# A change to a kernel

A Trainium2 kernel in raw Bass. Each change is traced through the code before it is run; then its result is given, and at the end why.

## The inputs

From the reference program:

~~~python
D_MODEL = 1024
BATCH = 1
SEQ = 1024
DEPTH = 1
DEC_BATCH = 8
DEC_SEQ = 4
PAST_LEN = 4096
PAGE_SIZE = 128
D_MIX = D_MODEL
HG_WIDTH = D_MIX // 2
HG_HEADS = 4
HG_DK = HG_WIDTH // HG_HEADS
HG_DV = HG_DK
HG_CHUNK = 64
NSA_WIDTH = D_MIX - HG_WIDTH
NSA_HEADS = 8
NSA_DK = NSA_WIDTH // NSA_HEADS
NSA_KV_HEADS = 2
NSA_GROUP = NSA_HEADS // NSA_KV_HEADS
CMP_STRIDE = 16
CMP_BLOCK = 32
CMP_PARTS = CMP_BLOCK // CMP_STRIDE
CMP_HIDDEN = 4 * NSA_DK
SLC_BLOCK = 64
SLC_TOPK = 16
WINDOW = 512
WIN_QBLOCK = 128
SLC_QBLOCK = 16
N_KV_SLOTS = 4
D_FF = 2816
CONV_W = 3
EPS = 1e-6
COL_KV = N_KV_SLOTS * NSA_KV_HEADS * NSA_DK
COL_WIN = 2 * NSA_KV_HEADS * NSA_DK
COL_GATE = 3 * NSA_HEADS
SPLITS = (HG_WIDTH, HG_WIDTH, HG_WIDTH, HG_WIDTH, NSA_WIDTH, COL_KV, COL_WIN, COL_GATE)
D_IN = 4 * HG_WIDTH + NSA_WIDTH + COL_KV + COL_WIN + COL_GATE
kernel_name = "hgrn2_nsa_convffn_hybrid_step"
_drawn_inputs = setup_inputs
def setup_inputs(seed: int = 0) -> dict:
    key = jax.random.key(seed)
    ks = jax.random.split(key, 24)
    f32 = jnp.float32
    nrm = lambda k, shape, scale=1.0: scale * jax.random.normal(k, shape, f32)
    n_pages = PAST_LEN // PAGE_SIZE
    n_used = DEC_BATCH * n_pages
    n_pool = n_used + n_used // 4
    win_len = min(WINDOW, PAST_LEN)
    page_table = jax.random.permutation(ks[3], n_pool)[:n_used].reshape(DEC_BATCH, n_pages).astype(jnp.int32)
    return {
        "x_prompt": nrm(ks[0], (BATCH, SEQ, D_MODEL)),
        "x_sample": nrm(ks[1], (DEC_BATCH, DEC_SEQ, D_MODEL)),
        "cache_nsa_kv": nrm(ks[2], (DEPTH, n_pool, PAGE_SIZE, N_KV_SLOTS, NSA_KV_HEADS, NSA_DK)),
        "cache_win_kv": nrm(ks[4], (DEPTH, DEC_BATCH, win_len, 2, NSA_KV_HEADS, NSA_DK)),
        "state_hgrn": nrm(ks[5], (DEPTH, DEC_BATCH, HG_HEADS, HG_DK, HG_DV), 0.3),
        "state_ffn_conv": nrm(ks[6], (DEPTH, DEC_BATCH, CONV_W - 1, D_FF)),
        "page_table": page_table,
        "norm1": 1.0 + nrm(ks[7], (DEPTH, D_MODEL), 0.05),
        "w_in": nrm(ks[8], (DEPTH, D_MODEL, D_IN), D_MODEL ** -0.5),
        "hg_lb_logits": nrm(ks[9], (DEPTH + 1, HG_WIDTH)),
        "hg_norm": 1.0 + nrm(ks[10], (DEPTH, HG_WIDTH), 0.05),
        "cmp_pe": nrm(ks[11], (DEPTH, 2, CMP_PARTS, CMP_STRIDE, NSA_DK), 0.5),
        "cmp_w1": nrm(ks[12], (DEPTH, 2, CMP_PARTS, CMP_STRIDE, NSA_DK, CMP_HIDDEN), (CMP_BLOCK * NSA_DK) ** -0.5),
        "cmp_w2": nrm(ks[13], (DEPTH, 2, CMP_HIDDEN, NSA_DK), CMP_HIDDEN ** -0.5),
        "w_out": nrm(ks[14], (DEPTH, D_MIX, D_MODEL), D_MIX ** -0.5),
        "norm2": 1.0 + nrm(ks[15], (DEPTH, D_MODEL), 0.05),
        "w_gate": nrm(ks[16], (DEPTH, D_MODEL, D_FF), D_MODEL ** -0.5),
        "w_val": nrm(ks[17], (DEPTH, D_MODEL, D_FF), D_MODEL ** -0.5),
        "conv_w": nrm(ks[18], (DEPTH, CONV_W, D_FF), CONV_W ** -0.5),
        "conv_b": nrm(ks[19], (DEPTH, D_FF), 0.02),
        "w_down": nrm(ks[20], (DEPTH, D_FF, D_MODEL), D_FF ** -0.5),
        "norm_f": 1.0 + nrm(ks[21], (D_MODEL,), 0.05),
    }
def setup_inputs(seed=0):
    import zlib
    import numpy as np
    out = dict(_drawn_inputs(seed))
    spreads = {}
    factors = {'conv_b': 5.743}
    for name, (base, spread) in spreads.items():
        noise = np.random.default_rng([zlib.crc32(name.encode()), seed]).standard_normal(out[name].shape)
        drawn = base * np.exp(spread * noise) if base else spread * noise
        out[name] = jnp.asarray(drawn.astype(out[name].dtype))
    for name, factor in factors.items():
        out[name] = (out[name] * factor).astype(out[name].dtype)
    return out
~~~

## The kernel

This version passes the check below. Parts that the changes do not touch are left out, as marked.

~~~python
from contextlib import ExitStack
import concourse.bass as bass
from concourse import mybir
F32 = mybir.dt.float32
F32R = mybir.dt.float32r
I32 = mybir.dt.int32
U32 = mybir.dt.uint32
ALU = mybir.AluOpType
ACT = mybir.ActivationFunctionType
AX = mybir.AxisListType
P = 128
D = 1024
KD = D // P
T = 1024
DB, DS = 8, 4
DT = DB * DS
TOK = T + DT
NT = T // P + 1
# ... lines 19 to 26 left out
FF = 2816
QW = D // 4
PW = 352
# ... lines 30 to 39 left out
class Steps:
    def __init__(self, eng, sem, base=0):
        self.eng, self.sem, self.base, self.n = eng, sem, base, 0
    def __call__(self, ins):
        self.n += 1
        ins.then_inc(self.sem, 1)
        self.eng.wait_ge(self.sem, self.base + self.n)
# ... lines 47 to 52 left out
    at = np.arange(P + DT)
# ... lines 54 to 74 left out
def project_in(nc, io, keep, scratch, consts_sb):
# ... lines 76 to 97 left out
    with ExitStack() as ctx:
        sb = lambda name, shape, dt=F32: ctx.enter_context(nc.sbuf_tensor(name, shape, dt))
        sem = lambda name: counted(ctx.enter_context(nc.semaphore(name)), consts_sb["used"][1])
# ... lines 101 to 128 left out
        xt_ready, low_added, w1H_ready = sem("p1_xt_ready"), sem("p1_low_added"), sem("p1_w1H_ready")
# ... lines 130 to 139 left out
        kept = [sem("p1_kept_dve"), sem("p1_kept_act")]
# ... lines 141 to 146 left out
        def rows(t):
            return P if t < NT - 1 else DT
        def evacuate(eng, u, kind, g, a, n0, nw, copy, gate=None, lows=None):
# ... lines 150 to 392 left out
        def _(pe):
# ... lines 394 to 404 left out
            def unit(u):
# ... lines 406 to 411 left out
                if u >= 8:
                    pe.wait_ge(kept[on_act[u - 8]], nth[u - 8])
# ... lines 414 to 438 left out
def prompt_attention(nc, io, keep, scratch, consts_sb):
# ... lines 440 to 442 left out
    NQ = T // P
# ... lines 444 to 490 left out
    with ExitStack() as ctx:
        sb = lambda name, shape, dt=F32: ctx.enter_context(nc.sbuf_tensor("a4_" + name, shape, dt))
        sem = lambda name: ctx.enter_context(nc.semaphore("p4_" + name))
# ... lines 494 to 537 left out
        def _(sp):
# ... lines 539 to 554 left out
            for a in range(NG * NQ):
# ... lines 556 to 563 left out
                if a == NQ + 4:
                    sp.wait_ge(qL_ready, R)
                    for t in range(2):
                        sp.wait_ge(oT_out[t], 16 * (NQ // 2 + 1))
                        rows = slice(t * P, t * P + P)
                        done = consts_sb["soft"][f"p5_front_in{t}"]
                        sp.dma_start(keep["o_front"][:, t, 0:HGW], scratch["o_mix"][rows, 0:HGW]).then_inc(done, 16)
                        sp.dma_start(keep["o_front"][:, t, HGW:D].rearrange("p (k c) -> p k c", k=4),
                                     scratch["o_T"][:, rows].rearrange("(k p) c -> p k c", p=P)).then_inc(done, 16)
                        sp.dma_start(keep["x_front"][:, t], io["x_prompt"][0, rows, :]).then_inc(done, 16)
            for i in range(2):
                sp.wait_ge(oT_out[i], 16 * (NG * NQ // 2))
# ... lines 576 to 661 left out
        def _(dve):
            forget(dve, consts_sb["used"][7])
            for e in range(4):
                dve.wait_ge(kH_ready, e + 1)
                at = (slice(None), e // 2, slice(512 * (e % 2), 512 * (e % 2) + 512))
                nc.vector.scalar_tensor_tensor(KT[1][:, 1][at], pt[e % 3][:].rearrange("p b c -> p (b c)"), SCALE, KT[1][:, 0][at].bitcast(F32),
                                               ALU.mult, ALU.subtract).then_inc(kL_ready, 1)
# ... lines 669 to 680 left out
            def maximum(u, b):
                s = ps[(u.fill0 + b) % 2]
                dve.wait_ge(s_ready, u.fill0 + b + 1)
                if u.kind == CMP:
# ... lines 685 to 688 left out
                    nc.vector.tensor_tensor(Pc[u.g][:, 2 * b:2 * b + 2].rearrange("p r t n -> p (r t) n"), s3,
                                            m.unsqueeze(2).to_broadcast([P, 2 * NQ, CB]), ALU.subtract).then_inc(cs_ready, 1)
# ... lines 691 to 714 left out
            def rest_of(u, k):
# ... lines 716 to 719 left out
                nc.vector.tensor_tensor(lo, src, hi.bitcast(F32), ALU.subtract).then_inc(l_ready, 1)
# ... lines 721 to 748 left out
        def _(pe):
# ... lines 750 to 800 left out
            def values(u, k):
                G = u.group0 + k
                a = u.g * NQ + u.qt
                out = acc[:]
                pe.wait_ge(l_ready, G + 1)
                if u.kind == SLC and k == 0:
                    if a == NQ:
                        pe.wait_ge(vL_ready, 2)
                    if a >= 1:
                        pe.wait_ge(half_ready, a)
                done = u.kind == WND and k == u.groups - 1
                if u.pair and done:
                    nc.tensor.matmul(out, VC[:, 0, u.g, :], PcH[:], start=False, stop=False)
                    last = nc.tensor.matmul(out, VC[:, 0, u.g, :], PcL[:], start=False, stop=True)
                else:
                    v = V2[u.g][:, u.kind - 1, u.blocks[k], :]
                    nc.tensor.matmul(out, v, PTH[:, G % 3, :], start=(u.kind == SLC and k == 0), stop=False)
                    last = nc.tensor.matmul(out, v, PTL[:, G % 3, :], start=False, stop=False)
                last.then_inc(pv_ready, 1)
                if done and not u.pair:
                    nc.tensor.matmul(out, VC[:, 1, u.g, :], PcH[:], start=False, stop=False)
                    nc.tensor.matmul(out, VC[:, 1, u.g, :], PcL[:], start=False, stop=True).then_inc(pv_ready, 1)
# ... lines 823 to 843 left out
def project_out(nc, io, keep, scratch, consts_sb):
    ident, hf = consts_sb["ident"], keep["hf"]
    with ExitStack() as ctx:
        sb = lambda name, shape: ctx.enter_context(nc.sbuf_tensor("a5_" + name, shape, F32))
        sem = lambda name: ctx.enter_context(nc.semaphore("p5_" + name))
# ... lines 849 to 857 left out
        py = [ctx.enter_context(nc.psum_tensor(f"py{i}", [P, 512], F32)) for i in range(4)]
# ... lines 859 to 862 left out
        g2_in, x1_out = sem("g2_in"), [soft["p5_x1_out0"], soft["p5_x1_out1"]]
        o_in = [sem(f"o_in{i}") for i in range(3)]
# ... lines 865 to 871 stand in the diff
        NF = FF // P
        conv = keep["conv_rows"]
# ... lines 874 to 907 left out
        def _(pool):
# ... lines 909 to 916 left out
            for t in range(NT):
                r = rows_of(t)
                pool.wait_ge(x1_ready, 2 * t + 2)
# ... lines 920 to 925 stand in the diff
        def _(act):
# ... lines 927 to 944 left out
            for t in range(NT):
# ... lines 946 to 961 left out
                if t == 5:
                    act.wait_ge(hT_kept, 10)
# ... lines 964 to 974 stand in the diff
            def rest_of_w(k):
                dve.wait_ge(wH_ready, k + 1)
                nc.vector.tensor_tensor(wL5[:, k], w5[k // 4][:, k % 4], wH5[:, k].bitcast(F32), ALU.subtract).then_inc(wL_ready, 1)
            def rest_of_o(t):
                r = rows_of(t)
                for h in range(2):
                    dve.wait_ge(oT_kept, 2 * t + h + 1)
                    low = oL[:, t % 2, 4 * h:4 * h + 4, 0:r] if t < NT - 1 else oH[:, t % 2, 4 * h:4 * h + 4, r:2 * r]
                    nc.vector.tensor_tensor(low, to[h][:, :, 0:r] if h == 0 or t == NT - 1 else o_T(t),
                                            oH[:, t % 2, 4 * h:4 * h + 4, 0:r].bitcast(F32), ALU.subtract).then_inc(oL_ready, 1)
# ... lines 985 to 994 left out
            def keep_hT(t):
                r = rows_of(t)
                for h in range(2):
                    dve.wait_ge(hT_ready, 2 * t + h + 1)
                    for c in range(2):
                        a, b = max(t * P, 528 * c), min(t * P + r, 528 * c + 528)
                        if a < b:
                            last = nc.vector.tensor_tensor(hf[:, c, 4 * h:4 * h + 4, a - 528 * c:b - 528 * c], th[h][:, :, a - t * P:b - t * P],
                                                           g2[:, 4 * h:4 * h + 4].unsqueeze(2).to_broadcast([P, 4, b - a]), ALU.mult)
# ... lines 1004 to 1011 stand in the diff
            for k in range(1, KD):
                rest_of_w(k)
            dve.wait_ge(g2_in, 16)
            for t in range(NT):
# ... lines 1016 to 1029 left out
                norm(t)
                if t >= 1:
# ... lines 1032 to 1046 stand in the diff
                return [(r, oH, wH5, k == 0, False), (r, oH, wL5, False, False), (r, oL, wH5, False, k == KD - 1)]
            if k == 0:
# ... lines 1049 to 1099 left out
M1, M6, M2, M7, M5, M4, M3 = range(7)
def feed_forward(nc, io, keep, scratch, consts_sb):
    ident = consts_sb["ident"]
    NF = FF // P
    HW = TOK // 4
# ... lines 1105 to 1107 left out
    NQ = D // QW
    NGR = NF // 2
    UNITS = NP * NQ
    PIECES = UNITS * NGR
    RING = 4
# ... lines 1113 to 1121 left out
    done_at = {x: n + 1 for n, x in enumerate(order)}
# ... lines 1123 to 1126 left out
    index = {m: n for n, m in enumerate(mats)}
    gate = lambda q: q % 2 == 0
    by_act = [x for x in order if x[1] in (M1, M6, M7) or (x[1] == M4 and gate(x[0]))]
# ... lines 1130 to 1144 stand in the diff
    for q in range(1, LAST, 2):
        pool_order += [(q, r, c) for r in (M2, M5, M3) for c in range(2)]
    pool_order += [(LAST, r, c) for c in range(2) for r in (M2, M5, M3)]
    multiplied_at = {x: n + 1 for n, x in enumerate(pool_order)}
    sums_order = [(q, r) for q in range(NF) for r in (M5, M6, M7, M3)]
    s_at = {x: n + 1 for n, x in enumerate(sums_order)}
    with ExitStack() as ctx:
        sb = lambda name, shape, dt=F32: ctx.enter_context(nc.sbuf_tensor("a6_" + name, shape, dt))
        sem = lambda name: ctx.enter_context(nc.semaphore("p6_" + name))
        U, C, cw = keep["U"], keep["C"], keep["cw"]
        tails = sb("tails", [P, NF, 2 * DB + 2])
        ss, ms, rt = sb("ss", [P, NT, NQ]), sb("ms", [P, NT]), sb("rt", [P, NT])
        with ExitStack() as views:
            view = lambda name, shape, dt=F32: views.enter_context(nc.sbuf_tensor("a6_" + name, shape, dt))
            aH02 = view("aH02", [P, NF, PW], F32R)
            view("behind_aH02", [P, 704])
            with ExitStack() as same:
                aT1 = same.enter_context(nc.sbuf_tensor("a6_aT1", [P, NF, PW], F32))
            aL1 = view("aL1", [P, NF, PW], F32R)
            aH1 = view("aH1", [P, NF, PW], F32R)
            small_tail = view("tail_tok", [2 * DB + 2, FF])
        b0c = sb("b0c", [P, 2, 2, 4, HW], F32R)
# ... lines 1167 to 1173 stand in the diff
        bset.update({(0, M4): b0c[:, 0], (0, M3): b0c[:, 1]})
        bset.update({(1, m): b1[:, m] for m in range(7)})
        BH, BL = (lambda c, m: bset[c, m][:, 0]), (lambda c, m: bset[c, m][:, 1])
        WH, WL = (lambda n: ring[n % SLOTS][:, 0]), (lambda n: ring[n % SLOTS][:, 1])
        aT = [keep["aT02"], aT1, keep["aT02"]]
        aL = [keep["aL02"], aL1, keep["aL02"]]
        aH = [aH02, aH1, aH02]
        wdraw, wdH, wdL = keep["raw"][:].rearrange("p k n -> p (k n)"), keep["wdH"], keep["wdL"]
# ... lines 1182 to 1187 stand in the diff
        w_used, ss_clear = sem("w_used"), sem("ss_clear")
        soft = consts_sb["soft"]
        wu_in = [soft[f"p6_wu_in{a}"] for a in range(2)]
        wd_in = [soft[f"p6_wd_in{i}"] for i in range(RING)]
        front_ready = [sem(f"front_in{j}") for j in range(NGR)]
        a_in = [None, soft["p6_a_in1"], soft["p6_a_in2"]]
# ... lines 1194 to 1204 left out
        def out_bank(q, r, c):
            if r in (M1, M6, M7, M4):
                return bank[(0, 6)[q % 2] + c][:, 0:HW]
            return bank[(2 if r == M2 else 4) + c][:, 0:HW]
        def part_of_w(q, r):
            k, side = {M1: (0, 0), M2: (1, 0), M4: (1, 1), M7: (0, 1), M3: (1, 0)}[r]
# ... lines 1211 to 1213 left out
        def b_source(c, m):
            k, side = {M1: (0, 0), M5: (0, 0), M6: (0, 0), M7: (0, 1), M2: (1, 0), M4: (1, 0), M3: (1, 1)}[m]
            return quarter(c, k, side)
# ... lines 1217 to 1221 left out
        def released(eng, i):
            n, g = i // NGR, i % NGR
            if g < NGR - 1:
                eng.wait_ge(w_used, (NGR - 1) * n + g + 1)
# ... lines 1226 to 1229 left out
        def next_pair(n, g):
            return (n // NQ + 1, NEXT[n % NQ, g]) if n // NQ + 1 < NP and (n % NQ, g) in NEXT else None
        prompt = lambda u, s: u[:, s:s + T]
        sample = lambda u, s: u[:, 2 + T:].rearrange("p (b t) -> p b t", b=DB)[:, :, s:s + DS]
        left = lambda c: slice(2 * HW * c, 2 * HW * c + HW)
        right = lambda c: slice(2 * HW * c + HW, 2 * HW * c + 2 * HW)
        all_split = lambda q: max(index[q, r] for r in range(7)) + 1
        @block.sync
        def _(sp):
# ... lines 1239 to 1245 stand in the diff
                sp.dma_start(raw[q % 2][:], w_up[q % 2][:, :, 2 * P * i:2 * P * i + 2 * P]).then_inc(wu_in[q % 2], 16)
            def pair_out(i, j, c=None):
                q = 2 * i + 1
                e = 1 if c is None else c
                sp.wait_ge(multiplied, multiplied_at[q, M5 if j else M3, e])
                if j:
                    sp.wait_ge(added, added_at[q, M4, e])
                at = slice(0, TOK) if c is None else slice(2 * HW * c, 2 * HW * c + 2 * HW)
                sp.dma_start(scratch["a_T"][2 * i + j][:, at], C[j][:, at]).then_inc(a_out, 16)
            def piece_in(i):
# ... lines 1256 to 1259 left out
                else:
                    sp.wait_ge(wdL_ready, i - RING + 1)
                sp.dma_start(slot(wdraw, i), w[:, 2 * g:2 * g + 2, c * QW:(c + 1) * QW]).then_inc(wd_in[i % RING], 16)
            def front_in(j):
                sp.dma_start(aT[0][:, 2 * j:2 * j + 2], scratch["a_T"][2 * j:2 * j + 2, :, 0:PW].rearrange("f p t -> p f t")).then_inc(front_ready[j], 16)
            raw_in(1)
            for q in range(1, LAST):
                raw_in(q + 1) if q + 1 <= LAST else None
                if q % 2 == 0:
                    pair_out(q // 2 - 1, 0)
                else:
                    pair_out(q // 2, 1)
            for i in range(RING):
                piece_in(i)
            sp.wait_ge(product, done_at[LAST, M7, 0])
# ... lines 1275 to 1288 stand in the diff
                    t0 = 2 * PW + P * i
                    sp.dma_start(io["y_prompt"][0, t0:t0 + P, :], rows_at(2, i)).then_inc(y_out[2], 16)
                else:
                    t0 = 2 * PW + 2 * P
                    sp.dma_start(io["y_prompt"][0, t0:T, :], keep["y_rows0"][0:T - t0, i]).then_inc(y_out[2], 16)
                    sp.dma_start(io["y_sample"].rearrange("b t d -> (b t) d"), keep["y_rows0"][T - t0:T - t0 + DT, i]).then_inc(y_out[2], 16)
            sp.wait_ge(a_out, 16 * (2 * (NGR - 1) + 4))
            sp.wait_ge(y_out[2], 64)
        @block.gpsimd
        def _(pool):
            def weight_sums(q):
                a = lambda r: part_of_w(q, r)
                if q >= 1:
                    pool.wait_ge(wu_in[q % 2], 16 * (q // 2 + 1))
                    pool.wait_ge(L_ready, index[q - 1, M5] + 1)
                    pool.wait_ge(L_ready, index[q - 1, M6] + 1)
                    pool.wait_ge(s_ready, s_at[q - 1, M3])
                else:
                    pool.wait_ge(wu_in[0], 16)
                nc.gpsimd.tensor_tensor(S[:, 0], a(M7), a(M4), ALU.add).then_inc(s_ready, 1)
                pool.wait_ge(s_ready, s_at[q, M5])
                nc.gpsimd.tensor_tensor(S[:, 1], S[:, 0], a(M1), ALU.subtract).then_inc(s_ready, 1)
                pool.wait_ge(s_ready, s_at[q, M6])
                nc.gpsimd.tensor_tensor(a(M7), a(M1), a(M7), ALU.subtract).then_inc(s_ready, 1)
            def fourth_sum(q):
                pool.wait_ge(L_ready, index[q, M2] + 1)
                pool.wait_ge(s_ready, s_at[q, M6])
                nc.gpsimd.tensor_tensor(part_of_w(q, M3), part_of_w(q, M2), S[:, 1], ALU.subtract).then_inc(s_ready, 1)
            def times_gate(q, r, c):
# ... lines 1318 to 1324 stand in the diff
                    pool.dma_start(rows_at(p, i), scratch["x1"][t0:t0 + n, :]).then_inc(x1_in[p], 16)
            def rows_out(p):
                for i, (c0, n) in enumerate(SUBS):
                    t0 = PW * p + c0
# ... lines 1329 to 1338 stand in the diff
                    for c in range(2):
                        times_gate(q - 1, M3, c)
                if not gate(q):
                    for c in range(2):
                        times_gate(q, M2, c)
                fourth_sum(q + 1)
                if not gate(q):
# ... lines 1346 to 1351 left out
            pool.wait_ge(added, len(by_dve))
            pool.wait_ge(multiplied, len(pool_order))
            rows_in(0)
            pool.wait_ge(a_out, 16 * (2 * (NGR - 1) + 4))
# ... lines 1356 to 1360 left out
            pool.wait_ge(d_ready, NQ)
# ... lines 1362 to 1370 left out
        def _(act):
            def high_of_w(n):
# ... lines 1373 to 1375 left out
                if r in (M1, M2, M4):
                    act.wait_ge(wu_in[q % 2], 16 * (q // 2 + 1))
                else:
# ... lines 1379 to 1386 stand in the diff
                    (high_of_w if what == "w" else high_of_b)(*x)
            def keep_product(q, r, c):
                act.wait_ge(product, done_at[q, r, c])
                if r == M4:
# ... lines 1391 to 1406 stand in the diff
            def high_w(i):
                if i < RING:
                    act.wait_ge(product, done_at[LAST, M5, 0])
                else:
                    released(act, i - RING)
                act.wait_ge(wd_in[i % RING], 16 * (i // RING + 1))
                nc.scalar.copy(wd_slot(wdH, i), slot(wdraw, i)).then_inc(wdH_ready, 1)
            def high_a(p, j):
                if p == 0:
# ... lines 1416 to 1422 stand in the diff
                if n == 0:
                    act.wait_ge(a_out, 16 * (2 * (NGR - 1) + 4))
# ... lines 1425 to 1428 left out
            def tail_rows(q):
                act.wait_ge(t_ready, q + 1)
                if q == 0:
                    act.wait_ge(multiplied, len(pool_order))
                n = min(4, NF - 4 * q)
                nc.scalar.copy(small_tail[:, 512 * q:512 * q + P * n], bank[4 + q % 2][0:18, 0:P * n]).then_inc(t_kept, 1)
            def squares(n):
                p, c = n // NQ, n % NQ
# ... lines 1437 to 1442 left out
            def roots(p):
# ... lines 1444 to 1455 stand in the diff
                    if (r, c) == ((M2, 1) if q < LAST else (M7, 0)):
                        gelu(q // 2, 0)
                if q == LAST and c == 1 and r in (M6, M7, M4):
                    j = (M6, M7, M4).index(r)
# ... lines 1460 to 1481 left out
        def _(dve):
            b, step = Steps(dve, b_step), Steps(dve, c_step)
            def low_of_w(n):
                dve.wait_ge(H_ready, n + 1)
# ... lines 1486 to 1501 stand in the diff
                    (low_of_w if what == "w" else low_of_b)(*x)
            def combine(q, r, c):
                dve.wait_ge(product, done_at[q, r, c])
                z = out_bank(q, r, c)
                if r == M4:
                    dve.wait_ge(g_ready, 2 * (q // 2) + 1)
                    nc.vector.tensor_tensor(C[1][:, left(c)], z, C[1][:, left(c)], ALU.mult).then_inc(added, 1)
                    return
# ... lines 1510 to 1524 stand in the diff
                step(nc.vector.tensor_copy(sample(u, 0)[:, :, 0:2], cw[:, f, 4:20].rearrange("p (b t) -> p b t", b=DB)))
                if i == 0:
                    step(nc.vector.memset(u[:, 0:2], 0.0))
                else:
                    dve.wait_ge(a_out, 16 * (2 * (i - 1) + (1 if j else 2)))
                if j:
                    dve.wait_ge(kept, kept_at[q, M4, 1])
                dve.wait_ge(added, added_at[q, M5 if j else M3, 1])
# ... lines 1533 to 1542 left out
                nc.vector.scalar_tensor_tensor(c_s, sample(u, 2), wj(2), c_s, ALU.mult, ALU.add).then_inc(c_ready, 1)
            def low_w(i):
                dve.wait_ge(wdH_ready, i + 1)
                nc.vector.tensor_tensor(wd_slot(wdL, i), slot(wdraw, i), wd_slot(wdH, i).bitcast(F32), ALU.subtract).then_inc(wdL_ready, 1)
            def low_a(p, j):
                dve.wait_ge(aH_ready, NGR * p + j + 1)
                at = slice(2 * j, 2 * j + 2)
                nc.vector.tensor_tensor(aL[p][:, at], aT[p][:, at], aH[p][:, at].bitcast(F32), ALU.subtract).then_inc(aL_ready, 1)
# ... lines 1551 to 1568 left out
            def finish(p, i):
                n = SUBS[i][1]
                if p == 0 and i == 0:
                    dve.wait_ge(nf_in, 16)
# ... lines 1573 to 1584 stand in the diff
                    conv(q // 2, 0)
                if q == LAST and c == 1 and r in (M6, M7, M4):
                    j = (M6, M7, M4).index(r)
# ... lines 1588 to 1592 left out
            for i in range(2, PIECES):
# ... lines 1594 to 1606 left out
                if n >= NQ and n % NQ == 1 and g < 3:
                    finish(n // NQ - 1, g)
# ... lines 1609 to 1613 left out
        @block.tensor
        def _(pe):
# ... lines 1616 to 1623 stand in the diff
                    pe.wait_ge(added, added_at[q - 1, M2, c])
                if r == M5 and q >= 1:
                    pe.wait_ge(added, added_at[q - 1, M3, c])
                if r in (M6, M7, M4):
                    pe.wait_ge(kept, kept_at[q, {M6: M1, M7: M6, M4: M7}[r], c])
                if r == M3:
                    pe.wait_ge(added, added_at[q, M5, c])
# ... lines 1631 to 1654 left out
            for i in range(PIECES):
# ... lines 1656 to 1658 left out
                if c == 0:
                    pe.wait_ge(aL_ready, NGR * p + g + 1)
                if i == 0:
                    pe.wait_ge(kept, kept_at[LAST - 1, M4, 1])
                if i == NGR:
                    pe.wait_ge(added, len(by_dve))
# ... lines 1665 to 1673 left out
                last.then_inc(w_used if g < NGR - 1 else d_ready, 1)
# ... lines 1675 to 1685 left out
def select(nc, io, keep, scratch, consts_sb):
# ... lines 1687 to 1690 left out
    NB = DB // 2
    ROWTOK = 16
    with ExitStack() as ctx:
        sb = lambda name, shape, dt=F32: ctx.enter_context(nc.sbuf_tensor("a5_" + name, shape, dt))
        sem = lambda name: counted(ctx.enter_context(nc.semaphore("p7_" + name)), consts_sb["used"][7])
# ... lines 1696 to 1737 left out
        NQ = T // P
# ... lines 1739 to 1744 left out
        front_in, blocks_front = consts_sb["soft"]["p7_front_in"], consts_sb["soft"]["p7_blocks_in"]
# ... lines 1746 to 1823 left out
        def _(act):
            act.wait_ge(rs_step, 1)
            nc.scalar.activation(rs[:], rs[:], ACT.Sqrt).then_inc(rs_root, 1)
            act.wait_ge(front_in, 48)
# ... lines 1828 to 2040 left out
        def _(pe):
# ... lines 2042 to 2105 left out
            def values(G, i):
                c = 4 * G + i
                pe.wait_ge(v_in[c % 3], 16 * (c // 3 + 1))
                for t in range(4):
                    for h in range(2):
                        n = 2 * (4 * i + t) + h
                        for b in range(NB):
                            r = slice(32 * b, 32 * b + 32)
                            last = nc.tensor.matmul(po[r, 0:P], PT[:, n, r], V[c % 3][:, b, h, t, :], start=(n == 0), stop=False)
                if i == 3:
                    for b in range(NB):
                        r = slice(32 * b, 32 * b + 32)
                        last = nc.tensor.matmul(po[r, 0:P], PnT[:, 0, r], vn[:, NB * G + b, 0, :], start=False, stop=True)
                last.then_inc(pv_ready, 1)
            def side_values(G):
                pe.wait_ge(pw_kept, G + 1)
                rows = [(b, slice(32 * (b % NB), 32 * (b % NB) + 32)) for b in range(NB * G, NB * G + NB)]
# ... lines 2123 to 2184 left out
def compress_and_scan(nc, io, keep, scratch, consts_sb):
# ... lines 2186 to 2195 left out
    with ExitStack() as ctx:
        sb = lambda name, shape, dt=F32: ctx.enter_context(nc.sbuf_tensor("a3_" + name, shape, dt))
        sem = lambda name: counted(ctx.enter_context(nc.semaphore("p3_" + name)), consts_sb["used"][3])
# ... lines 2199 to 2269 left out
        def rows(u):
            return P if u < DB else NCP
        def split(src, u, k, g, a):
            r = rows(u)
            s4 = src.rearrange("p (h a c) -> p h a c", h=2, a=2)[DK * g:DK * g + DK]
            return s4[:, :, a, :] if u < DB else s4[:, 0, a, 0:r]
# ... lines 2276 to 2362 left out
        def _(sp):
# ... lines 2364 to 2386 left out
            def values(j):
                u, i = j // 4, j % 4
                sp.wait_ge(x_in[j % 3], 32 * (j // 3 + 1))
                sp.dma_start(scratch["v_s"][u // 4, i, :, u % 4], X[j % 3][:, :, :, 384:512]).then_inc(v_out[j % 3], 16)
# ... lines 2391 to 2923 left out
def hybrid_step(nc, io):
    with ExitStack() as ctx:
        sb = lambda name, shape: ctx.enter_context(nc.sbuf_tensor(name, shape, F32))
        scratch = {
            "z_tok": nc.dram_tensor("z_tok", [TOK, 1816], F32).ap(),
            "q_T": nc.dram_tensor("q_T", [64, NH, TOK], F32).ap(),
            "x1": nc.dram_tensor("x1", [TOK, D], F32).ap(),
            "o_T": nc.dram_tensor("o_T", [HGW, T], F32).ap(),
            "o_mix": nc.dram_tensor("o_mix", [TOK, D], F32).ap(),
            "s_x": nc.dram_tensor("s_x", [DB, 8, 32, 512], F32).ap(),
            "v_s": nc.dram_tensor("v_s", [2, 4, P, DB // 2, 2, 4, P], F32).ap(),
            "a_T": nc.dram_tensor("a_T", [FF // P, P, TOK], F32).ap(),
            "hq": nc.dram_tensor("hq", [3, HH, P, TOK], F32).ap(),
            "kvc": nc.dram_tensor("kvc", [DB, P, 512], F32).ap(),
# ... lines 2938 to 2944 left out
        consts["soft"] = {n: ctx.enter_context(nc.semaphore(n)) for n in (
# ... lines 2946 to 3009 left out
        with ExitStack() as high:
            at = lambda stack, name, shape, dt=F32: stack.enter_context(nc.sbuf_tensor(name, shape, dt))
            HW = TOK // 4
# ... lines 3013 to 3072 left out
~~~

## The check

Each version is built for the chip and then run in the instruction-level simulator with its race detector on. The run must end, and the outputs must be finite and agree with the reference within bounds. A version can fail by a data race, a semaphore race, a deadlock, NaN or inf, wrong values, a read of memory that it has not written, or a refusal by the build. The simulator fills memory that was never written with NaN and refuses most reads of bytes that still belong to an earlier tile.

## Change 1, to the kernel above

~~~diff
--- before.py
+++ after.py
@@ -865,7 +865,8 @@
         (oT_ready, oT_kept, y_ready, x1_ready, ss_ready, ms_ready, root_ready, rstd_ready, xs_ready, hT_ready, hT_kept) = (
             sem(n) for n in ("oT_ready", "oT_kept", "y_ready", "x1_ready", "ss_ready", "ms_ready", "root_ready", "rstd_ready",
                              "xs_ready", "hT_ready", "hT_kept"))
-        low_added, bH_ready, b_step = sem("low_added"), sem("bH_ready"), sem("b_step")
+        low_added, bH_ready, bL_ready, t2_ready = sem("low_added"), sem("bH_ready"), sem("bL_ready"), sem("t2_ready")
+        b_sum, t3L_ready = sem("b_sum"), sem("t3L_ready")
         scaled = sem("scaled")
         quarter, BH, BL = keep["quarter"], keep["BH"], keep["BL"]
         rs = keep["hg_ss"]
@@ -920,6 +921,14 @@
                 pool.dma_start(scratch["x1"][t * P:t * P + r, :], x1[0:r, t % 2, :]).then_inc(x1_out[t % 2], 16)
                 if t + 3 < NT:
                     normalize(t + 3)
+                if t == 6:
+                    pool.wait_ge(bL_ready, 1)
+                    nc.gpsimd.tensor_tensor(quarter(0, 0, 0), quarter(0, 0, 1), quarter(0, 0, 0), ALU.subtract).then_inc(b_sum, 1)
+                    pool.wait_ge(b_sum, 1)
+                    nc.gpsimd.tensor_tensor(quarter(0, 0, 1), quarter(0, 1, 1), quarter(0, 0, 1), ALU.subtract).then_inc(b_sum, 1)
+                if t == 7:
+                    pool.wait_ge(bH_ready, 4)
+                    nc.gpsimd.tensor_tensor(BL(0, 3), quarter(0, 0, 1), BH(0, 3).bitcast(F32), ALU.subtract).then_inc(t3L_ready, 1)
             pool.wait_ge(x1_out[0], 16 * 5)
             pool.wait_ge(x1_out[1], 16 * 4)
         @block.scalar
@@ -964,11 +973,12 @@
                     nc.scalar.copy(BH(0, 0), quarter(0, 0, 0)).then_inc(bH_ready, 1)
                     nc.scalar.copy(BH(0, 2), quarter(0, 1, 0)).then_inc(bH_ready, 1)
                 if t == 7:
-                    act.wait_ge(b_step, 4)
+                    act.wait_ge(b_sum, 1)
                     nc.scalar.copy(BH(0, 4), quarter(0, 0, 0)).then_inc(bH_ready, 1)
+                    act.wait_ge(b_sum, 2)
                     nc.scalar.copy(BH(0, 3), quarter(0, 0, 1)).then_inc(bH_ready, 1)
                 if t == 8:
-                    act.wait_ge(b_step, 7)
+                    act.wait_ge(t2_ready, 1)
                     nc.scalar.copy(BH(0, 1), quarter(0, 0, 0)).then_inc(bH_ready, 1)
         @block.vector
         def _(dve):
@@ -1004,8 +1014,7 @@
                     last.then_inc(hT_kept, 1)
             def low_b(n, m, k, side):
                 dve.wait_ge(bH_ready, n)
-                b(nc.vector.tensor_tensor(BL(0, m), quarter(0, k, side), BH(0, m).bitcast(F32), ALU.subtract))
-            b = Steps(dve, b_step)
+                nc.vector.tensor_tensor(BL(0, m), quarter(0, k, side), BH(0, m).bitcast(F32), ALU.subtract).then_inc(bL_ready, 1)
             lows = Steps(dve, low_added)
             rest_of_w(0)
             rest_of_o(0)
@@ -1032,15 +1041,13 @@
                     keep_hT(t - 1)
                 if t == 6:
                     low_b(1, 0, 0, 0)
-                    b(nc.vector.tensor_tensor(quarter(0, 0, 0), quarter(0, 0, 1), quarter(0, 0, 0), ALU.subtract))
-                    b(nc.vector.tensor_tensor(quarter(0, 0, 1), quarter(0, 1, 1), quarter(0, 0, 1), ALU.subtract))
                     low_b(2, 2, 1, 0)
-                if t == 7:
+                if t == 8:
                     low_b(3, 4, 0, 0)
-                    low_b(4, 3, 0, 1)
-                    b(nc.vector.tensor_tensor(quarter(0, 0, 0), quarter(0, 1, 1), quarter(0, 0, 0), ALU.subtract))
+                    dve.wait_ge(bL_ready, 3)
+                    nc.vector.tensor_tensor(quarter(0, 0, 0), quarter(0, 1, 1), quarter(0, 0, 0), ALU.subtract).then_inc(t2_ready, 1)
+            keep_hT(NT - 1)
             low_b(5, 1, 0, 0)
-            keep_hT(NT - 1)
         def products(t, k):
             r = rows_of(t)
             if t < NT - 1:
@@ -1130,15 +1137,20 @@
     by_dve = [x for x in order if x[1] in (M2, M5, M3) or (x[1] == M4 and not gate(x[0]))]
     kept_at = {x: n + 1 for n, x in enumerate(by_act)}
     added_at = {x: n + 1 for n, x in enumerate(by_dve)}
-    head = {None: [("w", 0), ("w", 1), ("b", 0, M3)], (0, M1, 0): [("b", 0, M4), ("w", 2)], (0, M2, 0): [("w", 3), ("w", 4), ("b", 1, M1)],
-            (0, M6, 0): [("w", 5), ("b", 1, M2)], (0, M5, 0): [("b", 1, M5)], (0, M7, 0): [("b", 1, M6)], (0, M4, 0): [("b", 1, M7)],
-            (0, M1, 1): [("b", 1, M4)], (0, M2, 1): [("b", 1, M3)], (0, M6, 1): [("w", 6), ("w", 7)], (0, M5, 1): [("w", 8)],
-            (0, M7, 1): [("w", 9), ("w", 10)], (0, M4, 1): [("w", 11), ("w", 12)]}
-    b_order = [x[1:] for items in head.values() for x in items if x[0] == "b"]
-    b_at = {x: n + 1 for n, x in enumerate(b_order)}
-    def ahead(x):
-        if x is None or x[0] == 0 and x in head:
+    head_act = {None: [("w", 0), ("w", 1), ("b", 0, M3)], (0, M1, 0): [("w", 2), ("w", 3), ("w", 4), ("b", 1, M1)],
+                (0, M6, 0): [("b", 0, M4), ("w", 5), ("b", 1, M3)], (0, M7, 0): [("b", 1, M2), ("b", 1, M5)],
+                (0, M4, 0): [("b", 1, M6), ("b", 1, M7)], (0, M1, 1): [("b", 1, M4)], (0, M6, 1): [("w", 6), ("w", 7)],
+                (0, M5, 1): [("w", 8)], (0, M7, 1): [("w", 9), ("w", 10)], (0, M4, 1): [("w", 11), ("w", 12)]}
+    head_dve = {None: [("w", 0), ("w", 1), ("w", 2), ("w", 3), ("w", 4), ("b", 1, M1), ("b", 0, M4), ("w", 5)],
+                (0, M2, 0): [("b", 1, M2)], (0, M5, 0): [("b", 1, M5)], (0, M4, 0): [("b", 1, M6), ("b", 1, M7), ("b", 1, M4)],
+                (0, M6, 1): [("w", 6), ("w", 7)], (0, M5, 1): [("w", 8)], (0, M7, 1): [("w", 9), ("w", 10)], (0, M4, 1): [("w", 11), ("w", 12)]}
+    bH_at = {x[1:]: n + 1 for n, x in enumerate([x for items in head_act.values() for x in items if x[0] == "b"])}
+    bL_at = {x[1:]: n + 1 for n, x in enumerate([x for items in head_dve.values() for x in items if x[0] == "b"])}
+    def ahead(x, head):
+        if x in head:
             return head[x]
+        if x[0] == 0:
+            return []
         n = index[x[0], x[1]] + SLOTS
         return [("w", n)] if x[2] == 1 and n < len(mats) else []
     pool_order = []
@@ -1167,7 +1179,7 @@
         b1 = sb("b1", [P, 7, 2, 4, HW], F32R)
         ring = keep["ring"] + [sb(f"ring{i}", [P, 2, 4, P], F32R) for i in range(4, SLOTS)]
         S = sb("S", [P, 2, 4, P])
-        mt = sb("mt", [P, 3, 2, HW])
+        mt = sb("mt", [P, 2, 3, 2, HW])
         raw = [keep["raw"], keep["raw1"]]
         quarter = keep["quarter"]
         bset = dict(keep["b"])
@@ -1182,6 +1194,7 @@
         bank = [ctx.enter_context(nc.psum_tensor(f"f{i}", [P, 512], F32)) for i in range(8)]
         product, H_ready, L_ready, bH_ready, bL_ready, b_step = (sem(n) for n in (
             "product", "H_ready", "L_ready", "bH_ready", "bL_ready", "b_step"))
+        pool_sum, poolL_ready = sem("pool_sum"), sem("poolL_ready")
         s_ready, kept, added, multiplied, c_step, c_ready, g_ready, a_out = (sem(n) for n in (
             "s_ready", "kept", "added", "multiplied", "c_step", "c_ready", "g_ready", "a_out"))
         wdH_ready, wdL_ready, aH_ready, aL_ready = (sem(n) for n in ("wdH_ready", "wdL_ready", "aH_ready", "aL_ready"))
@@ -1239,7 +1252,8 @@
             w_up = [io[w][0].rearrange("(k p) n -> p k n", p=P) for w in ("w_gate", "w_val")]
             def raw_in(q):
                 if q == 1:
-                    sp.wait_ge(bL_ready, max(b_at[0, M3], b_at[0, M4]))
+                    sp.wait_ge(bL_ready, bL_at[0, M4])
+                    sp.wait_ge(poolL_ready, 1)
                 else:
                     sp.wait_ge(L_ready, all_split(q - 2))
                 i = q // 2
@@ -1275,14 +1289,15 @@
             sp.wait_ge(a_out, 16 * 2 * (NGR - 1))
             for j in range(NGR - 1):
                 front_in(j)
-            for c in range(2):
-                for j in (1, 0):
-                    pair_out(NGR - 1, j, c)
-                if c == 0:
-                    sp.wait_ge(a_out, 16 * 2 * NGR)
-                    front_in(NGR - 1)
+            for j in (1, 0):
+                pair_out(NGR - 1, j, 0)
+            sp.wait_ge(a_out, 16 * 2 * NGR)
+            front_in(NGR - 1)
             for i in range(RING, PIECES):
                 piece_in(i)
+                if i == RING + 3:
+                    for j in (1, 0):
+                        pair_out(NGR - 1, j, 1)
             for i in range(len(SUBS)):
                 sp.wait_ge(out_ready, 6 + i + 1)
                 if i < 2:
@@ -1318,7 +1333,7 @@
                 j, m, at = {M2: (0, 0, left(c)), M5: (1, 2, right(c)), M3: (0, 1, right(c))}[r]
                 pool.wait_ge(g_ready, 2 * (q // 2) + (1 if j else 2))
                 pool.wait_ge(added, added_at[q, r, c])
-                nc.gpsimd.tensor_tensor(C[j][:, at], C[j][:, at], mt[:, m, c], ALU.mult).then_inc(multiplied, 1)
+                nc.gpsimd.tensor_tensor(C[j][:, at], C[j][:, at], mt[:, q % 2, m, c], ALU.mult).then_inc(multiplied, 1)
             def rows_in(p):
                 for i, (c0, n) in enumerate(SUBS):
                     t0 = PW * p + c0
@@ -1329,10 +1344,27 @@
                     pool.wait_ge(out_ready, 3 * p + i + 1)
                     pool.dma_start(io["y_prompt"][0, t0:t0 + n, :], rows_at(p, i)).then_inc(y_out[p], 16)
             def part_in(p):
-                pool.dma_start(aT[p][:], scratch["a_T"][:, :, PW * p:PW * p + PW].rearrange("f p t -> p f t")).then_inc(a_in[p], 16)
-            for q in range(2):
-                weight_sums(q)
-                fourth_sum(q)
+                for j in range(NGR):
+                    pool.wait_ge(w_used, (NGR - 1) * (NQ * (p - 1) + (1 - p // 2)) + (1 if p == 1 else 0) + j)
+                    pool.dma_start(aT[p][:, 2 * j:2 * j + 2], scratch["a_T"][2 * j:2 * j + 2, :, PW * p:PW * p + PW].rearrange("f p t -> p f t")
+                                   ).then_inc(a_in[p], 16)
+            def block_sum(out, x, y):
+                nc.gpsimd.tensor_tensor(out, x, y, ALU.subtract).then_inc(pool_sum, 1)
+            def low_of_last(c):
+                pool.wait_ge(bH_ready, bH_at[c, M3])
+                nc.gpsimd.tensor_tensor(BL(c, M3), b_source(c, M3), BH(c, M3).bitcast(F32), ALU.subtract).then_inc(poolL_ready, 1)
+            weight_sums(0)
+            block_sum(quarter(0, 1, 0), quarter(0, 1, 0), quarter(0, 0, 0))
+            low_of_last(0)
+            fourth_sum(0)
+            pool.wait_ge(b_step, 1)
+            block_sum(quarter(1, 0, 1), quarter(1, 1, 1), quarter(1, 0, 1))
+            pool.wait_ge(b_step, 2)
+            pool.wait_ge(bL_ready, bL_at[1, M2])
+            block_sum(quarter(1, 1, 0), quarter(1, 1, 0), quarter(1, 0, 0))
+            low_of_last(1)
+            weight_sums(1)
+            fourth_sum(1)
             for q in range(1, LAST):
                 weight_sums(q + 1)
                 if q >= 2 and not gate(q - 1):
@@ -1379,8 +1411,10 @@
                     act.wait_ge(s_ready, s_at[q, r])
                 nc.scalar.copy(WH(n), w_source(q, r)).then_inc(H_ready, 1)
             def high_of_b(c, m):
-                if (c, m) in ((0, M4), (1, M5), (1, M6), (1, M7), (1, M4)):
-                    act.wait_ge(b_step, {(0, M4): 1, (1, M5): 2, (1, M7): 3, (1, M6): 4, (1, M4): 5}[c, m])
+                if (c, m) in ((1, M5), (1, M6)):
+                    act.wait_ge(b_step, {M5: 1, M6: 2}[m])
+                if (c, m) in ((0, M4), (1, M7), (1, M4)):
+                    act.wait_ge(pool_sum, {(0, M4): 1, (1, M7): 2, (1, M4): 3}[c, m])
                 nc.scalar.copy(BH(c, m), b_source(c, m)).then_inc(bH_ready, 1)
             def split(items):
                 for what, *x in items:
@@ -1391,16 +1425,17 @@
                     if q >= 2:
                         act.wait_ge(c_ready, q - 1)
                     else:
-                        act.wait_ge(bL_ready, max(b_at[0, M3], b_at[0, M4]))
+                        act.wait_ge(bL_ready, bL_at[0, M4])
+                        act.wait_ge(poolL_ready, 1)
                     nc.scalar.copy(U[1][:, 2 + 2 * HW * c:2 + 2 * HW * c + HW], out_bank(q, r, c)).then_inc(kept, 1)
                     return
                 m, before = {M1: (0, M2), M6: (1, M3), M7: (2, M5)}[r]
-                if q >= 1:
-                    if gate(q - 1):
-                        act.wait_ge(added, added_at[q - 1, before, c])
+                if q >= 2:
+                    if gate(q):
+                        act.wait_ge(added, added_at[q - 2, before, c])
                     else:
-                        act.wait_ge(multiplied, multiplied_at[q - 1, before, c])
-                nc.scalar.copy(mt[:, m, c], out_bank(q, r, c)).then_inc(kept, 1)
+                        act.wait_ge(multiplied, multiplied_at[q - 2, before, c])
+                nc.scalar.copy(mt[:, q % 2, m, c], out_bank(q, r, c)).then_inc(kept, 1)
             def gelu(i, j):
                 act.wait_ge(c_ready, 2 * i + (1 if j else 2))
                 nc.scalar.activation(C[j][:], C[j][:], ACT.Gelu_apprx_tanh).then_inc(g_ready, 1)
@@ -1416,7 +1451,7 @@
                     act.wait_ge(front_ready[j], 16)
                     act.wait_ge(product, done_at[LAST, M3, 0 if j < 6 else 1])
                 else:
-                    act.wait_ge(a_in[p], 16)
+                    act.wait_ge(a_in[p], 16 * NGR)
                 nc.scalar.copy(aH[p][:, 2 * j:2 * j + 2], aT[p][:, 2 * j:2 * j + 2]).then_inc(aH_ready, 1)
             def results(n):
                 act.wait_ge(d_ready, n + 1)
@@ -1444,12 +1479,12 @@
                 act.wait_ge(ms_ready, p + 1)
                 nc.scalar.activation(rt[:, 3 * p:3 * p + 3], ms[:, 3 * p:3 * p + 3], ACT.Sqrt).then_inc(root_ready, 1)
             act.wait_ge(wu_in[0], 16)
-            split(head[None])
+            split(head_act[None])
             for x in order:
                 q, r, c = x
                 if x in kept_at:
                     keep_product(*x)
-                split(ahead(x))
+                split(ahead(x, head_act))
                 if q >= 1 and not gate(q):
                     if (r, c) == ((M1, 1) if q < LAST else (M1, 0)):
                         gelu(q // 2, 1)
@@ -1486,16 +1521,13 @@
                 nc.vector.tensor_tensor(WL(n), w_source(*mats[n]), WH(n).bitcast(F32), ALU.subtract).then_inc(L_ready, 1)
             def low_of_b(c, m):
                 less = lambda out, x, y: b(nc.vector.tensor_tensor(out, x, y, ALU.subtract))
-                if (c, m) == (0, M4):
-                    less(quarter(0, 1, 0), quarter(0, 1, 0), quarter(0, 0, 0))
-                if (c, m) == (1, M4):
-                    less(quarter(1, 1, 0), quarter(1, 1, 0), quarter(1, 0, 0))
-                dve.wait_ge(bH_ready, b_at[c, m])
+                dve.wait_ge(bH_ready, bH_at[c, m])
                 nc.vector.tensor_tensor(BL(c, m), b_source(c, m), BH(c, m).bitcast(F32), ALU.subtract).then_inc(bL_ready, 1)
                 if (c, m) == (1, M1):
+                    dve.wait_ge(bL_ready, bL_at[c, m])
                     less(quarter(1, 0, 0), quarter(1, 0, 1), quarter(1, 0, 0))
-                    less(quarter(1, 0, 1), quarter(1, 1, 1), quarter(1, 0, 1))
                 if (c, m) == (1, M5):
+                    dve.wait_ge(bL_ready, bL_at[c, m])
                     less(quarter(1, 0, 0), quarter(1, 1, 1), quarter(1, 0, 0))
             def split(items):
                 for what, *x in items:
@@ -1510,15 +1542,16 @@
                 m, of, j, at = {M2: (0, M1, 0, left(c)), M5: (2, M7, 1, right(c)), M3: (1, M6, 0, right(c))}[r]
                 dve.wait_ge(kept, kept_at[q, of, c])
                 if not gate(q):
-                    nc.vector.tensor_tensor(mt[:, m, c], z, mt[:, m, c], ALU.add).then_inc(added, 1)
+                    nc.vector.tensor_tensor(mt[:, q % 2, m, c], z, mt[:, q % 2, m, c], ALU.add).then_inc(added, 1)
                     return
                 if q == 0:
-                    dve.wait_ge(bL_ready, max(b_at[0, M3], b_at[0, M4]))
+                    dve.wait_ge(bL_ready, bL_at[0, M4])
+                    dve.wait_ge(poolL_ready, 1)
                 n = min(HW, T - at.start)
-                last = nc.vector.tensor_tensor(U[j][:, 2 + at.start:2 + at.start + n], z[:, 0:n], mt[:, m, c, 0:n], ALU.add)
+                last = nc.vector.tensor_tensor(U[j][:, 2 + at.start:2 + at.start + n], z[:, 0:n], mt[:, q % 2, m, c, 0:n], ALU.add)
                 if n < HW:
                     rows = lambda v: v[:, n:HW].rearrange("p (b t) -> p b t", b=DB)
-                    last = nc.vector.tensor_tensor(sample(U[j], 2), rows(z), rows(mt[:, m, c]), ALU.add)
+                    last = nc.vector.tensor_tensor(sample(U[j], 2), rows(z), rows(mt[:, q % 2, m, c]), ALU.add)
                 last.then_inc(added, 1)
             def conv(i, j):
                 f, q, u = 2 * i + j, 2 * i, U[j]
@@ -1573,12 +1606,12 @@
                 dve.wait_ge(root_step, p + 1)
                 y = rows_at(p, i)
                 nc.vector.scalar_tensor_tensor(y, y, rt[0:n, 3 * p + i:3 * p + i + 1], normf[0:n], ALU.mult, ALU.mult).then_inc(out_ready, 1)
-            split(head[None])
+            split(head_dve[None])
             for x in order:
                 q, r, c = x
                 if x in added_at:
                     combine(*x)
-                split(ahead(x))
+                split(ahead(x, head_dve))
                 if gate(q) and (r, c) == (M4, 1):
                     conv(q // 2, 1)
                 if gate(q) and (r, c) == (M3, 1):
@@ -1616,8 +1649,10 @@
             def one_product(q, r, c):
                 n = index[q, r]
                 pe.wait_ge(L_ready, n + 1)
-                if q == 0 and (c, r) in b_at:
-                    pe.wait_ge(bL_ready, b_at[c, r])
+                if q == 0 and (c, r) in bL_at:
+                    pe.wait_ge(bL_ready, bL_at[c, r])
+                if q == 0 and r == M3:
+                    pe.wait_ge(poolL_ready, c + 1)
                 if r == M1 and q >= 2:
                     pe.wait_ge(*((kept, kept_at[q - 2, M4, c]) if gate(q) else (added, added_at[q - 2, M4, c])))
                 if r == M2 and q >= 1:
~~~

### Trace

1. Hunks in order.
 - project_out: `b_step` goes; `bL_ready`, `t2_ready`, `b_sum`, `t3L_ready` come. Two block sums on `quarter(0,..)` and `BL(0,3)` move to Pool (t 6, 7). ACT's waits at t 7, 8 change. DVE's T2 moves to t 8.
 - feed_forward: `head` splits into `head_act` and `head_dve`, `b_at` into `bH_at` and `bL_at`, and `ahead` is rewritten.
 - `mt` gains a dimension of 2. `pool_sum` and `poolL_ready` appear. `raw_in(1)`, `pair_out`, `part_in`, `block_sum`, `low_of_last`, `high_of_b`, `low_of_b`, `keep_product`, `combine`, `high_a` and PE's b waits follow.

2. project_out, data order. ACT's `BH(0, 0)` and `BH(0, 2)` give bH 1, 2 after hT_kept 10. DVE at t 6: `low_b(1, 0, 0, 0)` gives bL 1, then `low_b(2, ...)` gives bL 2. Pool at t 6 waits bL 1 and overwrites quarter(0,0,0); both earlier readers, ACT's copy and DVE's low part, are done by then. Pool waits b_sum 1 before it overwrites quarter(0,0,1), which its first sum read. ACT at t 7 waits b_sum 1 and 2, giving bH 3, 4. Pool's `BL(0, 3)` waits bH 4, which follows b_sum 2. DVE at t 8 waits bH 3, gives bL 3, waits bL 3, then overwrites quarter(0,0,0) and raises `t2_ready`. ACT gives bH 5; `low_b(5, ...)` waits for that. Each access is ordered by a semaphore, none by issue order alone.

3. Can these waits form a cycle? Pool blocks at t 6 only after issuing its x1 store of t 6, and `normalize(t + 3)` ends at t 5. The t 8 wait is the last statement of ACT's loop, so ACT's own work for t 8 precedes it and DVE's norm(8) is fed. No cycle is visible. GpSimd touches only SBUF here, which is legal.

4. feed_forward's b items. ACT order: bH (0,M3)=1, (1,M1)=2, (0,M4)=3, (1,M3)=4, (1,M2)=5, (1,M5)=6, (1,M6)=7, (1,M7)=8, (1,M4)=9. DVE order: bL (1,M1)=1, (0,M4)=2, (1,M2)=3, (1,M5)=4, (1,M6)=5, (1,M7)=6, (1,M4)=7. DVE's prefix reaches (0,M4) at bH 3, which ACT gives after (0,M6,0); PE needs only w0..w2 and kept (M1,0) for that, and DVE has split w2 by then. Pool's b_step 2 needs DVE's (1,M5), bH 6, which ACT gives after (0,M7,0); ACT's (1,M6) waits b_step 2 later. (1,M4) needs pool_sum 3, after b_step 2 and bL 3. This part advances.

5. The w items. Question: is every weight n still split exactly once? The removed function returned `head[x]` for x in head and otherwise fell through to `n = index[x[0], x[1]] + SLOTS` when x[2] is 1. The old head held c=1 keys for M1, M2, M6, M5, M7 and M4 of q 0, but none for (0,M3,1), so that x fell through and split a weight. SLOTS is in left-out lines, but it can be derived. The old head covers w 0 to 12. The passing code must split 13 and up once each, because `low_of_w` waits `H_ready, n + 1`. The six (q 0) matrices with head keys do not fall through, and the other indices start at 6, the first six being w0 to w5. So 6 + SLOTS = 13 and SLOTS = 7. A SLOTS of 6 would have split w12 twice.

6. The new code is `if x in head: return head[x]` and then `if x[0] == 0: return []`. (0,M3,1) is in neither head_act (keys up to (0,M4,1)) nor head_dve. Both dicts again end at ("w", 12). So (0,M3,1) now returns nothing. Its index is 7 if (1,M1) comes before it, and the lost item is w14, the weight of (1,M3). From q 1 on, (1,M1,1) gives 13. Nobody splits w14, on ACT or on DVE.

7. Follow the counts. There are 7 * 22 = 154 matrices, so 153 are now split and H_ready ends at 153. After the head, H_ready is 13. ACT's w13 makes it 14 and its w15 makes it 15, while DVE's low_of_w(15) waits `H_ready, 16`, so it blocks until ACT's w16. From there DVE's low part n starts only after ACT's n + 1. PE's (1,M3,0) waits L_ready 15, which w15's own increment meets, and then multiplies slot 14 % 7 = 0, still holding (0,M3)'s weight: wrong numbers, but no unordered access, since later waits have become stricter by one.

8. Does the run get past the middle? ACT's next item comes one product later, and PE has weights up to seven ahead, so the lag of one mostly fits; the left-out waits of `high_of_w` are not needed for the end. At the end DVE's low part 153 waits `H_ready, 154`, with at most 153 increments in the program. PE's product of index 153 waits `L_ready, 154` likewise. Neither is ever met. If a middle wait blocks sooner, it is the same hang.

9. Remaining places. `mt[:, q % 2, ...]` holds 2*3*2*264*4 = 12672 bytes, 6336 more than before; the total cannot be formed. keep_product waits on q - 2, `added` for gate and `multiplied` for the others, matching who last read that half. `part_in` now raises a_in by 16 * NGR, and high_a waits 16 * NGR. For p 1 the w_used start is 10*(0+1)+1 = 11 and for p 2 it is 10*4 = 40, in the unit of `released`. The late pair_out for c=1 still reaches the a_out total 2*(NGR-1)+4. No earlier fault shows.

10. Weighing: the missing w14 is certain on every schedule. Its stale product comes first in time but is only seen at the output comparison, which is never reached, as the weight counters fall one short of their last waits. The forecast is a hang.

Verdict before the run: it deadlocks (chance of passing: 6 in 100).

### Result

The version deadlocked.

~~~text
DeadlockException: Deadlock detected!
simulate(): machine quiescent with 8 timeline(s) still parked — deadlock:
  Core 0: DVE is stuck at I-22734 (TensorTensor, kernel.py:1521): p6_H_ready (Sem175) is 153 and must be >= 154. Everything found on this core that adds to it has run; ACT I-20895 (TensorCopy, kernel.py:1412) is the last in program order.
  Core 0: PE is stuck at I-27386 (EventSemaphore, just before kernel.py:1669): p6_L_ready (Sem174) is 152 and must be >= 153. DVE I-22734 (TensorTensor, kernel.py:1521) would add 1, but DVE is stuck at it.
  Core 0: ACT is stuck at I-20908 (Activation, kernel.py:1441): p6_c_ready (Sem141) is 21 and must be >= 22. DVE I-22751 (TensorScalarPtr, kernel.py:1576) would add 1, but comes 10 instructions after I-22734, where DVE is stuck.
  Core 0: SP is stuck at I-19129 (EventSemaphore, just before kernel.py:1268): p6_multiplied (Sem139) is 60 and must be >= 62. PL I-19860 (TensorTensor, kernel.py:1336) would add 1, but comes 1 instruction after I-19859, where PL is stuck; 5 more instructions would add to it.
  Core 0: PL is stuck at I-19859 (EventSemaphore, just before kernel.py:1336): p6_g_ready (Sem142) is 21 and must be >= 22. ACT I-20908 (Activation, kernel.py:1441) would add 1, but ACT is stuck at it.
~~~

## Trying a fix

Step 6 found it: `if x[0] == 0` also stops (0,M3,1), losing w14. DVE's `low_of_w(153)` therefore needs `p6_H_ready` 154 against 153. It leaves `p6_L_ready` at 152, where PE needs 153; ACT, SP and PL wait behind. Only M3 must fall through again.

~~~diff
--- before.py
+++ after.py
@@ -1150,5 +1150,5 @@
         if x in head:
             return head[x]
-        if x[0] == 0:
+        if x[0] == 0 and x[1] != M3:
             return []
         n = index[x[0], x[1]] + SLOTS
~~~

Only (0,M3,1) now reaches the index formula in both engines and yields w14; (0,M3,0) still yields nothing and the other units of q 0 stay blocked. Both counts reach 154. The allocation is unchanged. The risk is a second fault in the tail that the hang hid: the late `pair_out`, the per-pair `part_in` waits, or the larger `mt`. Their printed orders look sound, so a pass is likelier. Chance of passing: 77 in 100.

The patched version passed the check.

The run confirms that the weight counts close and that nothing in the tail was hidden behind the hang, with the waits of `part_in` now executed; the patched version was not run on a chip. The patch cures the fault: it restores a missing split, adds no wait beyond those of that split itself and gives up no part of the change. The number 14 for the lost weight, in the cause and the forecast, rests on left-out lines.

## Why change 1 failed

Deciding rule, from the code: a wait for n + 1 is met by any n + 1 increments. With one item missing, each later wait of `low_of_w` needs the increment of the item after its own, and the last wait has no such item. Before the change, the guard `x[0] == 0 and x in head` protected the count: an item of q 0 without a key fell through to `index + SLOTS`.

A chip would hang too, since the increment exists in no instruction stream. Before that, the product using the lost weight read a stale slot, likely for (1, M3); no run shows that value.

The trace in hindsight. The forecast was right, by the right cause; step 6 decided it. Step 10 is false in "the weight counters fall one short of their last waits": that holds for `H_ready` (153 against 154), but `L_ready` stops at 152 against a last wait of 154, two short. Step 8's wait of 154 for index 153 is never reached: PE parks one earlier, at 153 for index 152.

Step 8's doubt whether the middle runs through is settled: it does. Steps 5 to 7 inferred SLOTS = 7 from the printed head lists and took (0, M3) at index 7, both of which are set in left-out lines, and that the lost weight is that of (1, M3) is likewise inferred; the missing increment fits. Step 9's `part_in` waits, 11 + j and 40 + j, were not reached in the failing run; the patched version keeps them and passed with them.

To carry over. When a lookup with a fall-through is rewritten as two tables and an early return, list the items that used the fall-through and count the increments against the last counted wait.
